# A change to a kernel

A Trainium2 kernel in raw Bass. Each change is traced through the code before it is run; then its result is given, and at the end why.

## The inputs

From the reference program:

~~~python
D_MODEL = 1024
BATCH = 1
SEQ = 512
DEPTH = 2
N_MIXERS = 3
D_FF = 2816
LN_EPS = 1e-5
ALPHA = (2 * DEPTH) ** 0.25
BETA = (8 * DEPTH) ** -0.25
GRID_W = 64
NA_HEADS = 16
NA_HEAD_DIM = D_MODEL // NA_HEADS
NA_ROWS = 8
NA_COLS = 16
NA_QB = 16
HGRN_HEAD_DIM = 128
HGRN_HEADS = D_MODEL // HGRN_HEAD_DIM
HGRN_CHUNK = 64
S5_GROUP_CH = 16
S5_STATE = 64
S5_GROUPS = D_MODEL // S5_GROUP_CH
S5_GROUP_BLOCK = 16
N_NA_LAYERS = (DEPTH + N_MIXERS - 1) // N_MIXERS
N_HGRN_LAYERS = (DEPTH + N_MIXERS - 2) // N_MIXERS
N_S5_LAYERS = (DEPTH + N_MIXERS - 3) // N_MIXERS
kernel_name = 'hybrid_na_hgrn2_s5_macaron_deepnorm_encoder'
_drawn_inputs = setup_inputs
def setup_inputs(seed: int = 0) -> dict:
    key = jax.random.key(seed)
    ks = jax.random.split(key, 24)
    d = D_MODEL
    def nrm(k, shape, s):
        return jax.random.normal(k, shape, jnp.float32) * s
    s5_shape = (N_S5_LAYERS, 2, S5_GROUPS, S5_STATE)
    n_idx = jnp.arange(S5_STATE, dtype=jnp.float32)
    return {
        'x': nrm(ks[0], (BATCH, SEQ, d), 1.0),
        'c': nrm(ks[1], (BATCH, d), 1.0),
        'ada_w': nrm(ks[2], (DEPTH, d, 9 * d), d ** -0.5),
        'ada_b': nrm(ks[3], (DEPTH, 9 * d), 0.01),
        'ln_g': 1.0 + nrm(ks[4], (DEPTH, 3, d), 0.01),
        'ln_b': nrm(ks[5], (DEPTH, 3, d), 0.01),
        'ffn_w_in': nrm(ks[6], (DEPTH, 2, d, 2 * D_FF), d ** -0.5),
        'ffn_w_out': nrm(ks[7], (DEPTH, 2, D_FF, d), BETA * D_FF ** -0.5),
        'na_w_qkv': nrm(ks[8], (N_NA_LAYERS, d, 3 * d), d ** -0.5),
        'na_rpb': nrm(ks[9], (N_NA_LAYERS, NA_HEADS, 2 * NA_ROWS - 1, 2 * NA_COLS - 1), 0.1),
        'na_w_out': nrm(ks[10], (N_NA_LAYERS, d, d), BETA * d ** -0.5),
        'hgrn_w_in': nrm(ks[11], (N_HGRN_LAYERS, d, 5 * d), d ** -0.5),
        'hgrn_lb_logits': nrm(ks[12], (2, DEPTH, d), 0.1),
        'hgrn_norm_g': 1.0 + nrm(ks[13], (N_HGRN_LAYERS, d), 0.01),
        'hgrn_w_out': nrm(ks[14], (N_HGRN_LAYERS, d, d), BETA * d ** -0.5),
        's5_a_re': -0.5 + nrm(ks[15], s5_shape, 0.01),
        's5_a_im': math.pi * n_idx + nrm(ks[16], s5_shape, 0.01),
        's5_log_dt': jax.random.uniform(ks[17], (N_S5_LAYERS, 2, S5_GROUPS), jnp.float32, math.log(1e-3), math.log(1e-1)),
        's5_b_re': nrm(ks[18], (N_S5_LAYERS, S5_GROUPS, S5_STATE, S5_GROUP_CH), (2 * S5_GROUP_CH) ** -0.5),
        's5_b_im': nrm(ks[19], (N_S5_LAYERS, S5_GROUPS, S5_STATE, S5_GROUP_CH), (2 * S5_GROUP_CH) ** -0.5),
        's5_c_re': nrm(ks[20], (N_S5_LAYERS, S5_GROUPS, S5_GROUP_CH, S5_STATE), S5_STATE ** -0.5),
        's5_c_im': nrm(ks[21], (N_S5_LAYERS, S5_GROUPS, S5_GROUP_CH, S5_STATE), S5_STATE ** -0.5),
        's5_d': nrm(ks[22], (N_S5_LAYERS, d), 1.0),
        's5_w_out': nrm(ks[23], (N_S5_LAYERS, d, 2 * d), BETA * d ** -0.5),
    }
def setup_inputs(seed=0):
    import zlib
    import numpy as np
    out = dict(_drawn_inputs(seed))
    spreads = {}
    factors = {'ada_b': 7.337, 'na_rpb': 8.0, 'hgrn_lb_logits': 8.0, 'hgrn_norm_g': 8.0}
    for name, (base, spread) in spreads.items():
        noise = np.random.default_rng([zlib.crc32(name.encode()), seed]).standard_normal(out[name].shape)
        drawn = base * np.exp(spread * noise) if base else spread * noise
        out[name] = jnp.asarray(drawn.astype(out[name].dtype))
    for name, factor in factors.items():
        out[name] = (out[name] * factor).astype(out[name].dtype)
    return out
~~~

## The kernel

This version passes the check below. Parts that the changes do not touch are left out, as marked.

~~~python
from contextlib import ExitStack
import concourse.bass as bass
from concourse import mybir
class Phase:
    def __init__(self, kind, iters, body, kt, ffn=None, layer=None, sub=None, half=None, tile0=0, mixer=None, last=False,
                 per_tile=1, ln=None):
        self.kind, self.iters, self.body, self.kt = kind, iters, body, kt
        self.ffn, self.layer, self.sub, self.half, self.tile0 = ffn, layer, sub, half, tile0
        self.mixer, self.last, self.per_tile, self.ln = mixer, last, per_tile, ln
        self.ada = None
class AdaRide:
    def __init__(self, n, ride0, layer, half0, start=0):
        self.n, self.ride0, self.layer, self.half0, self.start = n, ride0, layer, half0, start
P = 128
# ... lines 15 to 21 left out
T = 512
D = 1024
KT = D // P
F = 2816
FT = F // P
LAYERS = 2
MODS = 9
# ... lines 29 to 33 left out
HD = D // NA_HEADS
# ... lines 35 to 37 left out
KEYS = ROWS * KW
KEY_START = [0, 8, 24, 32]
# ... lines 40 to 46 left out
HG_BANK = [0, 1, 2, 0, 1]
MIX_OUT_BANK = [[0, 1, 2, 4], [5, 0, 1, 2]]
CH = 64
NCH = T // CH
HALF_PAIRS = [12, 10]
NLN = 6
PIPELINED = ("na", "hg")
# ... lines 54 to 64 stand in the diff
        self.w_hi_done = sem("w_hi_done")
        self.w_lo_done = sem("w_lo_done")
        self.unit_done = sem("unit_done")
        self.pair_free = sem("pair_free")
        self.silu_done = sem("silu_done")
# ... lines 70 to 89 left out
        self.norm_done = sem("norm_done")
        self.h_hi_done = sem("h_hi_done")
        self.h32_done = sem("h32_done")
        self.h_ready = sem("h_ready")
# ... lines 94 to 97 left out
        self.vec_mm = sem("vec_mm")
# ... lines 99 to 104 left out
        self.xt_done = sem("xt_done")
        self.ada_step = sem("ada_step")
        self.acc_out_ready = sem("acc_out_ready")
        self.ada_reduced = sem("ada_reduced")
# ... lines 109 to 174 left out
        self.boot_loaded = [sem(f"boot_loaded{s}") for s in range(8)]
        self.ada_loaded = [sem(f"ada_loaded{s}") for s in range(4)]
        self.tab_loaded = [sem(f"tab_loaded{s}") for s in range(2)]
def plan_phases():
    phases = []
    def add(**k):
        phases.append(Phase(**k))
    for ffn in range(4):
        layer, sub = ffn // 2, ffn % 2
        for half, pairs in enumerate(HALF_PAIRS):
            add(kind="in", ffn=ffn, layer=layer, sub=sub, half=half, iters=pairs // 2, body=4, kt=KT, tile0=half * HALF_PAIRS[0])
            add(kind="out", ffn=ffn, layer=layer, sub=sub, half=half, iters=KT // 2, body=4, kt=pairs // 2, tile0=half * HALF_PAIRS[0],
                last=half == 1, per_tile=2, ln=[0, 2, 3, 5][ffn])
# ... lines 188 to 195 left out
        phases[n].ada = AdaRide(m, ride - start, layer, half[layer] - start, start)
# ... lines 197 to 217 left out
def build(nc, x_in, c_in, ada_w, ada_b, ln_g, ln_b, ffn_w_in, ffn_w_out, na_w_qkv, na_rpb, na_w_out,
          hgrn_w_in, hgrn_lb_logits, hgrn_norm_g, hgrn_w_out, out):
    phases = plan_phases()
    ctx = ExitStack()
    with ctx:
        def sb(name, shape, dt=F32, where=ctx):
            return where.enter_context(nc.sbuf_tensor(name, shape, dt))
        sb("lead", [P, 96])
        x = sb("x", [P, KT, T])
        h_hi = sb("h_hi", [P, KT, T], F32R)
        h_lo = sb("h_lo", [P, KT, T], F32R)
        raw = [sb(f"raw{s}", [P, KT, P]) for s in range(4)]
        w_hi = [sb(f"w_hi{s}", [P, KT, P], F32R) for s in range(4)]
# ... lines 231 to 237 left out
        h32 = [sb(f"h32_{i}", [P, T]) for i in range(2)]
        ident = sb("ident", [P, P])
        mean_w = sb("mean_w", [P, P])
        head_w = sb("head_w", [P, P])
        one = sb("one", [P, 1])
# ... lines 243 to 245 left out
        c_silu = sb("c_silu", [P, KT])
        mods = sb("mods", [P, LAYERS, MODS, KT])
        A = sb("A", [P, NLN, KT])
        B = sb("B", [P, NLN, KT])
        M = sb("M", [P, NLN, KT])
        AG = sb("AG", [P, NLN, KT])
        AB = sb("AB", [P, NLN, KT])
        lb = sb("lb", [P, 2, KT])
        lb1 = sb("lb1", [P, 2, KT])
        small = sb("small", [P, 4, 2 * KT])
        sb("gap", [P, 112])
# ... lines 257 to 263 stand in the diff
            g_hi = sb("g_hi", [P, HALF_PAIRS[0], T], F32R, where=reg)
            g_lo = sb("g_lo", [P, HALF_PAIRS[0], T], F32R, where=reg)
# ... lines 266 to 273 stand in the diff
            ona_lo = sb("ona_lo", [P, KT, T], F32R, where=reg)
            q_sb = sb("q_sb", [P, GRID, ROWS], where=reg)
            k_sb = sb("k_sb", [P, ROWS, GRID], where=reg)
            v_win = sb("v_win", [P, CB, ROWS, KW], where=reg)
            v_key = sb("v_key", [P, CB * 2, P], where=reg)
            tab = [sb(f"tab{i}", [P, ROWS, TAB_C], where=reg) for i in range(2)]
            bias = [sb(f"bias{i}", [P, 3, KEYS], where=reg) for i in range(2)]
# ... lines 281 to 288 left out
        reg = ExitStack()
        with reg:
# ... lines 291 to 293 left out
            w_hi.append(sb("w_hi4", [P, KT, P], F32R, where=reg))
# ... lines 295 to 323 left out
        ps = ctx.enter_context(nc.psum_tensor("ps", [P, 8, 512], F32))
        S = Semaphores(lambda name: ctx.enter_context(nc.semaphore(name)))
# ... lines 326 to 332 left out
        ada = ada_w.rearrange("l (k p) n -> l k p n", p=P)
        def unit_of(ph, i, s):
            return ph.u0 + ph.body * i + s
        def source(ph, i, s):
# ... lines 337 to 346 left out
            k0 = ph.tile0 + (s % 2) * ph.kt
# ... lines 348 to 356 left out
        def drive(eng, convert, finish, end, after, ride=None):
            for n, ph in enumerate(phases):
                def steps(i):
# ... lines 360 to 385 left out
                if nxt is not None and nxt.body == 5:
                    convert(nxt, 0, 4)
        def ph_h(ph):
            return [0, 2, 3, 5][ph.ffn]
        def g_base(ph):
            return phases[ph.n - 1].p0
        @block.sync
        def _(sp):
            def load(ph, i, s):
                slot_free(sp, S.w_lo_done, ph, i, s)
                if ph.kind == "hg" and s == 4 and isinstance(i, int):
                    sp.wait_ge(S.unit_done, ph.u0)
                sp.dma_start(raw[s][:, 0:ph.kt, :], source(ph, i, s)).then_inc(S.w_loaded[s], 16)
            def ada_loads(ph, i, s):
                ride = i + ph.ada.ride0
                if not (isinstance(ride, int) and ride == 0):
                    if s == 3:
                        sp.wait_ge(S.acc_out_ready, ride + BOOT_Q)
                    else:
                        sp.wait_ge(S.ada_step, (ride - 1) * (KT - 1) + (BOOT_STEPS + 2 * s + 2))
                sp.dma_start(ada_raw[s][:], ada[ph.ada.layer, 2 * s:2 * s + 2, :, bass.ds((i + ph.ada.half0) * HM, HM)].rearrange("k p n -> p k n")
                             ).then_inc(S.ada_loaded[s], 16)
            def tab_loads(i):
                for hp in range(2):
                    if not isinstance(i, int):
                        sp.wait_ge(S.bias_done, i * 2 + hp - 1)
# ... lines 412 to 455 stand in the diff
                    sp.wait_ge(S.unit_done, ph.u0)
                    tab_loads(0)
                with sp.Fori(1, ph.iters) as i:
                    for s in range(ph.body):
                        load(ph, i, s)
                        if ph.ada is not None:
                            ada_loads(ph, i, s)
                    if ph.kind == "na":
                        tab_loads(i)
                nxt = phases[n + 1] if n + 1 < len(phases) else None
                for s in range(4):
                    if nxt is not None and s < nxt.body:
                        load(nxt, 0, s)
                    if nxt is not None and nxt.ada is not None and nxt.ada.start == 0:
                        ada_loads(nxt, 0, s)
                if nxt is not None and nxt.body == 5:
                    load(nxt, 0, 4)
            for t in range(T // P):
                sp.wait_ge(S.fin_left, t + 1)
                sp.wait_ge(S.fin_right, t + 1)
                sp.dma_start(out[0, t * P:(t + 1) * P, :], x_tok[:, t, :]).then_inc(S.out_done, 16)
            sp.wait_ge(S.out_done, 16 * (T // P))
        @block.scalar
        def _(act):
            def convert(ph, i, s):
                act.wait_ge(S.w_loaded[s], lot(ph, i, s))
                slot_free(act, S.unit_done, ph, i, s)
                nc.scalar.activation(w_hi[s][:, 0:ph.kt, :], raw[s][:, 0:ph.kt, :], ACT.Copy).then_inc(S.w_hi_done, 1)
            def finish(ph, i, s):
# ... lines 485 to 497 left out
                if ph.kind == "na":
                    if s == 0:
# ... lines 500 to 502 left out
                        nc.scalar.activation(q_sb[:, ::-1, ::-1].rearrange("p c r -> p r c"), ps[:, 0, :].rearrange("p (r c) -> p r c", r=ROWS),
                                             ACT.Copy, scale=HD ** -0.5).then_inc(S.q_ready, 1)
                        if not (isinstance(i, int) and i == 0):
                            keys_turned(i - 1)
                    if s == 2:
# ... lines 508 to 511 left out
                        for cb in range(CB):
                            k0 = KEY_START[cb]
# ... lines 514 to 521 left out
            def hgrn_step(ph, i, s):
                later = not (isinstance(i, int) and i == 0)
                bank = ps[:, HG_BANK[s], :]
                if s in (0, 1):
# ... lines 526 to 528 left out
                    nc.scalar.activation(f_sig[s][:], bank, ACT.Sigmoid).then_inc(S.ev_done, 1)
# ... lines 530 to 533 left out
                if s == 2:
# ... lines 535 to 538 left out
                    nc.scalar.activation(v_raw[:], bank, ACT.Copy).then_inc(S.ev_done, 1)
                    for d in range(2):
# ... lines 541 to 545 left out
                        nc.scalar.activation(lg[d][:], lg[d][:], ACT.Exp, scale=-1.0).then_inc(S.e2_done, 1)
                if s == 3:
# ... lines 548 to 553 left out
                    nc.scalar.activation(q_sig[:], bank, ACT.Sigmoid).then_inc(S.ev_done, 1)
# ... lines 555 to 558 left out
                if s == 4:
# ... lines 560 to 563 left out
                    nc.scalar.activation(gt_sig[:], bank, ACT.Sigmoid).then_inc(S.ev_done, 1)
# ... lines 565 to 582 left out
            def root(j, heads_gated):
                act.wait_ge(S.qs_done, heads_gated)
                act.wait_ge(S.ms_mm, j + 1)
                nc.scalar.activation(q_sig[:], ps[:, 3, :], ACT.Ln, bias=eps_col[:]).then_inc(S.lnv_done, 1)
                act.wait_ge(S.lnv_done, j + 1)
                nc.scalar.activation(q_sig[:], q_sig[:], ACT.Exp, scale=-0.5).then_inc(S.hrstd_done, 1)
            def exponent(j, hp):
                act.wait_ge(S.neg_done, j * 2 + hp + 1)
                for cb in range(CB):
                    ins = nc.scalar.activation(p_sb[hp][:, cb], p_sb[hp][:, cb], ACT.Exp,
                                               bias=p_neg[hp][:, cb:cb + 1], accum_out=p_sum[hp][:, cb:cb + 1])
# ... lines 594 to 602 left out
            def end(ph, i):
                if ph.kind == "na" and isinstance(i, int) and i == ph.iters - 1:
                    keys_turned(i)
                    second_turned(i)
                if ph.kind == "hg" and isinstance(i, int) and i == ph.iters - 1:
                    for d in range(2):
# ... lines 609 to 616 stand in the diff
                    if n * KT + k >= 2:
                        act.wait_ge(S.h_ready, n * KT + k - 1)
                    nc.scalar.activation(h32[k % 2][:], x[:, k, :], ACT.Identity, bias=B[:, n, k:k + 1],
                                         scale=A[:, n, k:k + 1]).then_inc(S.h32_done, 1)
            def after(ph, nxt):
                if ph.kind != "out" or not ph.last:
                    return
                n = ph.ln
                if nxt is not None and nxt.body > 3:
                    convert(nxt, 0, 3)
# ... lines 627 to 630 left out
                if n < NLN - 1:
                    make_h(n + 1)
                else:
                    for k in range(KT):
                        act.wait_ge(S.norm_done, (n + 1) * KT + k + 1)
                        nc.scalar.activation(x[:, k, :], x[:, k, :], ACT.Identity, bias=AB[:, n, k:k + 1],
                                             scale=AG[:, n, k:k + 1]).then_inc(S.fin_done, 1)
                    for t in range(T // P):
                        act.wait_ge(S.fin_mm, 2 * t + 1)
                        nc.scalar.activation(x_tok[:, t, 0:D // 2], ps[:, 2 * t, :], ACT.Copy).then_inc(S.fin_left, 1)
            def x_across(k):
# ... lines 642 to 668 stand in the diff
            count = {"cols": 0}
            def col(ins):
                count["cols"] += 1
                ins.then_inc(S.cols, 1)
                dve.wait_ge(S.cols, count["cols"])
            def convert(ph, i, s):
                dve.wait_ge(S.w_hi_done, unit_of(ph, i, s) + 1)
                nc.vector.tensor_tensor(w_lo[s][:, 0:ph.kt, :], raw[s][:, 0:ph.kt, :], w_hi[s][:, 0:ph.kt, :].bitcast(F32),
                                        ALU.subtract).then_inc(S.w_lo_done, 1)
            def finish(ph, i, s):
                if ph.kind == "in" and s % 2 == 1:
# ... lines 680 to 682 left out
                    nc.vector.tensor_tensor(g32[par][:], s_tmp[par][:], ps[:, s, :], ALU.mult).then_inc(S.pair_free, 1)
                    dve.wait_ge(S.pair_free, pair + 3)
                    nc.vector.tensor_scalar(g_hi[:, bass.ds(i * 2 + par, 1)], g32[par][:], 1.0, None, ALU.mult).then_inc(S.g_hi_done, 1)
# ... lines 686 to 688 left out
                if ph.kind == "out" and s % ph.per_tile == ph.per_tile - 1:
# ... lines 690 to 693 left out
                    bank = MIX_OUT_BANK[i][s] if ph.mixer is not None else 4 + j % 2
                    xo = x[:, bass.ds(tile, 1)]
                    if not ph.last:
                        if ph.ln > 0:
                            dve.wait_ge(S.x_ready, KT * ph.ln)
                        nc.vector.scalar_tensor_tensor(out=xo, in0=ps[:, bank, :], scalar=m[:, bass.ds(tile, 1)], in1=xo,
                                                       op0=ALU.mult, op1=ALU.add).then_inc(S.y_read, 1)
                    else:
# ... lines 702 to 706 left out
                        nc.vector.scalar_tensor_tensor(out=zt[j % 2][:], in0=ps[:, bank, :], scalar=m[:, bass.ds(tile, 1)],
                                                       in1=xo, op0=ALU.mult, op1=ALU.add).then_inc(S.y_read, 1)
                        dve.wait_ge(S.y_read, tile + ph.y0 + 3)
                        nc.vector.tensor_scalar(xo, zt[j % 2][:], 1.0, None, ALU.mult).then_inc(S.x_copied, 1)
# ... lines 711 to 731 left out
            def add_bias(j, hp):
# ... lines 733 to 745 left out
                nc.vector.tensor_scalar(p_neg[hp][:], p_max[hp][:], -1.0, None, ALU.mult).then_inc(S.neg_done, 1)
# ... lines 747 to 754 left out
            def attended(j):
# ... lines 756 to 759 left out
                nc.vector.tensor_scalar(ona_hi[:, bass.ds(j, 1)], zt[0][:], 1.0, None, ALU.mult).then_inc(S.o_hi_done, 1)
# ... lines 761 to 783 left out
            def hgrn_step(i, s):
# ... lines 785 to 797 left out
                if s == 3:
                    for d in range(2):
# ... lines 800 to 802 left out
                        nc.vector.tensor_tensor(kk[d][:], kk[d][:], lg[d][:], ALU.mult).then_inc(S.kk_done, 1)
# ... lines 804 to 807 left out
                    for d in range(2):
                        n = i * 2 + d
                        dve.wait_ge(S.e1_done, n + 1)
                        nc.vector.tensor_tensor(e1[d][:], q_raw[:], e1[d][:], ALU.mult).then_inc(S.qq_done, 1)
                if s == 4 and later:
                    normed(i - 1)
            def forget(i, d):
                n = i * 2 + d
                dve.wait_ge(S.ev_done, i * 5 + d + 1)
                nc.vector.tensor_scalar(f_sig[d][:], f_sig[d][:], lb1[:, d, bass.ds(i, 1)], lb[:, d, bass.ds(i, 1)],
                                        ALU.mult, ALU.add).then_inc(S.f_done, 1)
# ... lines 819 to 821 left out
                nc.vector.tensor_scalar(kk[d][:], f_sig[d][:], -1.0, 1.0, ALU.mult, ALU.add).then_inc(S.k1_done, 1)
            def decay(i, d):
# ... lines 824 to 827 left out
                nc.vector.tensor_tensor_scan(out=cum[d][:, ::step], data0=keep[d][:, ::step], data1=lg[d][:, ::step],
                                             initial=0.0, op0=ALU.mult, op1=ALU.add).then_inc(S.cum_done, 1)
# ... lines 830 to 832 left out
                last = (CH - 1) * (1 - d)
# ... lines 834 to 856 left out
            def states(j, d):
# ... lines 858 to 861 left out
                for m, ch in enumerate(order[:-1]):
# ... lines 863 to 865 left out
                    else:
                        dve.wait_ge(S.st_done, n * (NCH - 1) + m)
                        nc.vector.scalar_tensor_tensor(out=st[d][:, m], in0=st[d][:, m - 1], scalar=gam[d][:, ch:ch + 1],
                                                       in1=new, op0=ALU.mult, op1=ALU.add).then_inc(S.st_done, 1)
            def normed(j):
                dve.wait_ge(S.hrstd_done, j + 1)
                nc.vector.tensor_tensor(on[:], ps[:, 7, :], q_sig[:], ALU.mult).then_inc(S.n1_done, 1)
                dve.wait_ge(S.n1_done, j + 1)
                dve.wait_ge(S.gs_done, j + 1)
                nc.vector.scalar_tensor_tensor(out=on[:], in0=on[:], scalar=vec[:, 2, bass.ds(j, 1)], in1=gt[:],
                                               op0=ALU.mult, op1=ALU.mult).then_inc(S.n2_done, 1)
                dve.wait_ge(S.n2_done, j + 1)
                nc.vector.tensor_scalar(ohg_hi[:, bass.ds(j, 1)], on[:], 1.0, None, ALU.mult).then_inc(S.hhi_done, 1)
# ... lines 879 to 910 stand in the diff
                c0, c1 = h0 * HT, (h0 + len(rows)) * HT
                dve.wait_ge(S.ada_reduced, ph.ada.ride0 + ph.iters + BOOT_Q)
                nc.vector.tensor_tensor(mods[:, layer].rearrange("p a b -> p (a b)")[:, c0:c1],
                                        ps[:, 7, layer * MODS * KT + c0:layer * MODS * KT + c1], vec[:, layer, c0:c1],
# ... lines 915 to 926 stand in the diff
                sc = mods[:, layer, 3 * sub + 1]
                sh = mods[:, layer, 3 * sub]
                t = small[:, 2, 0:KT]
                col(nc.vector.tensor_scalar(t, sc, 1.0, None, ALU.add))
                col(nc.vector.tensor_tensor(A[:, n], g, t, ALU.mult))
                col(nc.vector.tensor_tensor(t, b, t, ALU.mult))
                col(nc.vector.tensor_tensor(B[:, n], t, sh, ALU.add))
            def scale(n, layer, sub):
                col(nc.vector.tensor_scalar(M[:, n], mods[:, layer, 3 * sub + 2], 1.0 if sub == 1 else 0.5, None, ALU.mult))
            def low_parts(n, k):
                dve.wait_ge(S.h32_done, n * KT + k + 1)
                nc.vector.tensor_tensor(h_lo[:, k, :], h32[k % 2][:], h_hi[:, k, :].bitcast(F32), ALU.subtract).then_inc(S.h_ready, 1)
            def after(ph, nxt):
                if ph.ada is not None:
                    take_mods(ph)
                    if ph.n == 0:
                        scale(0, 0, 0)
                    if ph.n == 2:
                        columns(1, 0, 1)
                        scale(1, 0, 1)
                        columns(2, 0, 2)
                        scale(2, 0, 2)
                    if ph.n == 6:
                        columns(3, 1, 0)
                        scale(3, 1, 0)
# ... lines 952 to 962 left out
                def normalise(k):
# ... lines 964 to 967 left out
                    nc.vector.tensor_tensor(x[:, k, :], x[:, k, :], ps[:, 7, :], ALU.mult).then_inc(S.norm_done, 1)
# ... lines 969 to 972 left out
                nc.vector.tensor_tensor(tok[:, 1], tok[:, 0], tok[:, 0], ALU.mult).then_inc(S.tok_done, 1)
# ... lines 974 to 992 left out
                for k in range(2, KT):
                    normalise(k)
                    if n < NLN - 1:
                        low_parts(n + 1, k - 2)
                if n < NLN - 1:
                    low_parts(n + 1, KT - 2)
                    low_parts(n + 1, KT - 1)
                else:
                    for t in range(T // P):
                        dve.wait_ge(S.fin_mm, 2 * t + 2)
                        nc.vector.tensor_copy(x_tok[:, t, D // 2:D], ps[:, 2 * t + 1, :]).then_inc(S.fin_right, 1)
            nc.vector.memset(one[:], 1.0).then_inc(S.const_done, 1)
            nc.vector.memset(eps_col[:], EPS).then_inc(S.const_done, 1)
            nc.vector.memset(mean_w[:], 1.0 / D).then_inc(S.pair_free, 2)
# ... lines 1007 to 1010 left out
            for dr in range(2):
# ... lines 1012 to 1014 left out
                col(nc.vector.tensor_tensor(mx, l0, l1, ALU.max))
                col(nc.vector.tensor_tensor(small[:, 0, dr * KT:(dr + 1) * KT], l0, mx, ALU.subtract))
                lb_in = nc.vector.tensor_tensor(small[:, 1, dr * KT:(dr + 1) * KT], l1, mx, ALU.subtract)
                if dr == 0:
# ... lines 1019 to 1056 stand in the diff
                ride_ada(phases[0], 0, s)
            drive(dve, convert, finish, end, after, ride_ada)
        @block.gpsimd
        def _(pool):
            nc.gpsimd.memset(ident[:], 0.0).then_inc(S.hconst, 1)
            pool.wait_ge(S.hconst, 1)
            nc.gpsimd.affine_select(out=ident[:], in_=ident[:], compare_op=ALU.not_equal, fill=1.0, base=0,
# ... lines 1064 to 1075 left out
            def next_residual(n):
                for k in range(KT):
                    pool.wait_ge(S.h32_done, (n + 1) * KT + k + 1)
                    nc.gpsimd.tensor_scalar(x[:, k, :], x[:, k, :], AG[:, n, k:k + 1], AB[:, n, k:k + 1],
                                            ALU.mult, ALU.add).then_inc(S.x_ready, 1)
# ... lines 1081 to 1140 left out
            def gates(i):
                later = not (isinstance(i, int) and i == 0)
                pool.wait_ge(S.ev_done, i * 5 + 4)
                nc.gpsimd.tensor_tensor(q_raw[:], q_raw[:], q_sig[:], ALU.mult).then_inc(S.qs_done, 1)
# ... lines 1145 to 1147 left out
                nc.gpsimd.tensor_tensor(gt[:], gt_raw[:], gt_sig[:], ALU.mult).then_inc(S.gs_done, 1)
                for d in range(2):
# ... lines 1150 to 1156 left out
                    nc.gpsimd.tensor_tensor(part(qg[d][:]), part(e1[d][:]),
                                            gam[d][:, lo:lo + NCH - 1].rearrange("p (a b) -> p a b", b=1).to_broadcast([P, NCH - 1, CH]),
                                            ALU.mult).then_inc(S.qg_done, 1)
# ... lines 1160 to 1192 left out
        def _(pe):
# ... lines 1194 to 1205 left out
            def first_units(ph, banks, n, free=None):
                for k in range(KT):
                    pe.wait_ge(S.h_hi_done, n * KT + k + 1)
# ... lines 1209 to 1217 left out
                for s, bank in enumerate(banks):
                    for k in range(KT):
                        if s == 0:
                            pe.wait_ge(S.h_ready, n * KT + k + 1)
                        ins = nc.tensor.matmul(ps[:, bank, :], w_hi[s][:, k, :], h_lo[:, k, :], start=False, stop=k == KT - 1)
                    ins.then_inc(S.unit_done, 1)
            def out_part(ph, s, ks, bank_free=None):
                hi, lo, ready = (ona_hi, ona_lo, S.o_ready) if ph.mixer == "na" else (ohg_hi, ohg_lo, S.ho_ready)
                bank = MIX_OUT_BANK[0][s]
# ... lines 1227 to 1236 left out
            def token_sums(bank, src, first):
                for b in range(T // P):
                    ins = nc.tensor.matmul(ps[:, bank, b:b + 1], src[:, b * P:(b + 1) * P], mean_w[:, 0:1], start=first and b == 0,
                                           stop=not first and b == T // P - 1, skip_group_check=True)
                return ins
            def spread(bank, row):
                for b in range(T // P):
                    ins = nc.tensor.matmul(ps[:, bank, b * P:(b + 1) * P], tok[:, row, b:b + 1].to_broadcast([P, P]), ident[:],
# ... lines 1245 to 1251 left out
            def keep_busy(ph, times):
                moving = ona_hi if ph.mixer == "na" else ohg_hi if ph.mixer == "hg" else g_hi
                for _ in range(times):
                    nc.tensor.matmul(ps[:, 3, :], w_hi[0][:, 0, :], moving[:, 0, :], start=True, stop=True)
            def statistics(ph):
# ... lines 1257 to 1262 left out
                pe.wait_ge(S.mean_taken, n + 1)
                spread(6, 0).then_inc(S.mean_spread, 1)
                keep_busy(ph, 1)
                pe.wait_ge(S.rstd_done, n + 1)
# ... lines 1267 to 1285 stand in the diff
                for k in range(h * HT, (h + 1) * HT):
                    if k >= 3:
                        pe.wait_ge(S.xt_done, k - 2)
# ... lines 1289 to 1308 stand in the diff
                    pe.wait_ge(S.mods_taken, ph.ada.n)
                for k in range(HT):
                    at = (i + ph.ada.half0) * HT + ph.ada.layer * MODS * KT + k
                    ins = nc.tensor.matmul(ps[:, 7, bass.ds(at, 1)], acc_out[:, k * P:(k + 1) * P], one[:], start=True, stop=True)
                ins.then_inc(S.ada_reduced, 1)
            def keys(j):
# ... lines 1315 to 1317 left out
                for w in range(CB * 2):
                    src = v_win[:, w // 2].rearrange("p a b -> p (a b)")[:, (w % 2) * P:(w % 2 + 1) * P]
                    ins = nc.tensor.transpose(ps[:, 5 + w // 4, (w % 4) * P:(w % 4 + 1) * P], src, ident[:])
# ... lines 1321 to 1330 left out
            def scores(i):
# ... lines 1332 to 1340 left out
                for cb in range(CB):
                    k0 = KEY_START[cb]
# ... lines 1343 to 1378 left out
            def hgrn(j, part):
# ... lines 1380 to 1417 left out
                if part == 3:
                    if not first:
                        pe.wait_ge(S.n1_done, j)
                    for d in range(2):
                        n = j * 2 + d
                        pe.wait_ge(S.am_ready, n + 1)
                        for b in range(T // P):
                            c = slice(b * P, (b + 1) * P)
                            nc.tensor.matmul(ps[:, 7, c], v_tok[:, c], am[d][:, c], start=d == 0 and b == 0, stop=False,
                                             skip_group_check=True)
                    for d in range(2):
# ... lines 1429 to 1431 left out
                        for m, ch in enumerate(order[1:]):
                            pe.wait_ge(S.st_done, n * (NCH - 1) + m + 1)
                            ins = nc.tensor.matmul(ps[:, 7, ch * CH:(ch + 1) * CH], st[d][:, m], qg[d][:, ch * CH:(ch + 1) * CH],
                                                   start=False, stop=d == 1 and m == NCH - 2, skip_group_check=True)
# ... lines 1436 to 1439 left out
            pe.wait_ge(S.const_done, 3)
            pe.wait_ge(S.c_in, 16 * 3)
            nc.tensor.transpose(ps[:, 6, 2 * P:2 * P + 48], vrow[0:48, 2, :], ident[0:48, 0:48]).then_inc(S.vec_mm, 1)
            pe.wait_ge(S.silu_c, 1)
            pe.wait_ge(S.small_in, 16 * 4)
# ... lines 1445 to 1471 stand in the diff
                    def units(i):
                        if ph.half == 0 and isinstance(i, int) and ph.n == 0:
                            pe.wait_ge(S.pair_free, 2)
                        elif ph.half == 0 and isinstance(i, int):
                            first_units(ph, range(4), ph_h(ph), ph.p0)
                        else:
                            for s in range(4):
                                if s % 2 == 0:
                                    pe.wait_ge(S.pair_free, i * 2 + (ph.p0 + s // 2 + 1))
                                unit(ph, i, s, s, h_hi, h_lo, None, True, True)
                        if ph.ada is not None and not (isinstance(i, int) and i < ph.ada.start):
# ... lines 1483 to 1512 left out
                if ph.kind == "na":
# ... lines 1514 to 1532 left out
                    last, nxt = ph.iters - 1, phases[ph.n + 1]
# ... lines 1534 to 1545 left out
                if ph.kind == "hg":
# ... lines 1547 to 1568 left out
                    last, nxt = ph.iters - 1, phases[ph.n + 1]
# ... lines 1570 to 1611 left out
~~~

## The check

Each version is built for the chip and then run in the instruction-level simulator with its race detector on. The run must end, and the outputs must be finite and agree with the reference within bounds. A version can fail by a data race, a semaphore race, a deadlock, NaN or inf, wrong values, a read of memory that it has not written, or a refusal by the build. The simulator fills memory that was never written with NaN and refuses most reads of bytes that still belong to an earlier tile.

## Change 1, to the kernel above

~~~diff
--- before.py
+++ after.py
@@ -54,11 +54,11 @@
 DVE_CENTRED = 4
 HM = D // 2
 HT = HM // P
-BOOT_Q = 4
-BOOT_COLS = D // BOOT_Q
-BOOT_KT = BOOT_COLS // P
-BOOT_DVE = 6
-BOOT_STEPS = BOOT_Q * (BOOT_DVE - 1)
+BOOT_K0 = [0, 4, 6, 8]
+BOOT_DVE = [8, 7, 7]
+BOOT_BASE = [0, 7, 13]
+BOOT_Q = 3
+BOOT_STEPS = 19
 X_BANK = [4, 5, 3]
 class Semaphores:
     def __init__(self, sem):
@@ -257,7 +257,7 @@
         reg = ExitStack()
         with reg:
             x_tok = sb("x_tok", [P, T // P, D], where=reg)
-            boot = [sb(f"boot{i}", [P, 2, 2, BOOT_COLS], where=reg) for i in range(8)]
+            boot = [sb(f"boot{i}", [P, D], where=reg) for i in range(8)]
             vrow = sb("vrow", [P, 3, P], where=reg)
         reg = ExitStack()
         with reg:
@@ -266,8 +266,8 @@
             s_tmp = [sb(f"s_tmp{i}", [P, T], where=reg) for i in range(2)]
             g32 = [sb(f"g32_{i}", [P, T], where=reg) for i in range(2)]
             ada_raw = [sb(f"ada_raw{i}", [P, 2, HM], where=reg) for i in range(4)]
-            acc = sb("acc", [P, HM], where=reg)
-            acc_out = sb("acc_out", [P, HM], where=reg)
+            acc = sb("acc", [P, D], where=reg)
+            acc_out = sb("acc_out", [P, D], where=reg)
         reg = ExitStack()
         with reg:
             ona_hi = sb("ona_hi", [P, KT, T], F32R, where=reg)
@@ -412,44 +412,49 @@
                     sp.dma_start(tab[hp][:].rearrange("p a b -> p (a b)"),
                                  bass.AP(tensor=table, offset=i * (2 * (RPB_R + 1) * TAB_C) + hp * (RPB_R + 1) * TAB_C,
                                          ap=[[1, QB], [TAB_C, ROWS], [1, ROWS * TAB_C]])).then_inc(S.tab_loaded[hp], 16)
-            def boot_load(q, j):
-                if q >= 2 and j == 0:
-                    sp.wait_ge(S.ada_reduced, q - 1)
-                b = (4 * q + j) % 8
-                for row in range(2):
-                    src = ada[0, 2 * j + row, :, 0:2 * D].rearrange("p (m q c) -> p m q c", m=2, q=BOOT_Q)
-                    sp.dma_start(boot[b][:, row], src[:, :, q, :]).then_inc(S.boot_loaded[b], 16)
+            def boot_load(q, row):
+                k0, k1 = BOOT_K0[q], BOOT_K0[q + 1]
+                src = ada[0, row, :, 0:2 * D].rearrange("p (m c) -> p m c", m=2)[:, :, k0 * P:k1 * P]
+                if q == 0:
+                    b, dst = row, boot[row][:]
+                else:
+                    b = (q - 1) * 4 + row // 2
+                    dst = boot[b][:, (row % 2) * HM:(row % 2 + 1) * HM]
+                    if row == 0 and q == 1:
+                        sp.wait_ge(S.ada_step, 4)
+                    elif row == 0:
+                        sp.wait_ge(S.acc_out_ready, 1)
+                sp.dma_start(dst.rearrange("p (m c) -> p m c", m=2), src).then_inc(S.boot_loaded[b], 16)
             def x_load(h):
                 c = slice(h * HM, (h + 1) * HM)
                 sp.dma_start(x_tok[:, :, c], x_in[0, :, c].rearrange("(t p) d -> p t d", p=P)).then_inc(S.x_loaded[h], 16)
             sp.dma_start(vrow[40:48, 2, :], c_in.rearrange("b (r p) -> (b r) p", p=P)).then_inc(S.c_in, 16)
             sp.dma_start(vrow[0:8, 2, :], hgrn_norm_g.rearrange("l (r p) -> (l r) p", p=P)).then_inc(S.c_in, 16)
             sp.dma_start(vrow[8:40, 2, :], hgrn_lb_logits.rearrange("a l (r p) -> (a l r) p", p=P)).then_inc(S.c_in, 16)
-            for j in range(3):
-                boot_load(0, j)
+            for row in range(4):
+                boot_load(0, row)
+            x_load(0)
             sp.dma_start(vrow[0:72, 0, :], ada_b[0].rearrange("(r p) -> r p", p=P)).then_inc(S.small_in, 16)
             sp.dma_start(vrow[0:72, 1, :], ada_b[1].rearrange("(r p) -> r p", p=P)).then_inc(S.small_in, 16)
             sp.dma_start(vrow[72:120, 0, :], ln_g.rearrange("l s (r p) -> (l s r) p", p=P)).then_inc(S.small_in, 16)
             sp.dma_start(vrow[72:120, 1, :], ln_b.rearrange("l s (r p) -> (l s r) p", p=P)).then_inc(S.small_in, 16)
-            boot_load(0, 3)
-            x_load(0)
+            for row in range(4, 8):
+                boot_load(0, row)
             load(phases[0], 0, 0)
             load(phases[0], 0, 1)
-            for j in range(4):
-                boot_load(1, j)
+            x_load(1)
+            for row in range(8):
+                boot_load(1, row)
             load(phases[0], 0, 2)
-            x_load(1)
+            load(phases[0], 0, 3)
+            for row in range(8):
+                boot_load(2, row)
             sp.wait_ge(S.tab_zero, 1)
             sp.dma_start(table[:].rearrange("h r c -> (h r) c").rearrange("(a b) c -> a (b c)", b=2), zsum[:, 0:2 * TAB_C]).then_inc(S.tab_init, 16)
-            for j in range(4):
-                boot_load(2, j)
-            load(phases[0], 0, 3)
-            for j in range(4):
-                boot_load(3, j)
+            for s in range(4):
+                ada_loads(phases[0], 0, s)
             sp.wait_ge(S.tab_init, 16)
             sp.dma_start(table[:, 0:RPB_R, 16:16 + RPB_C], na_rpb[0]).then_inc(S.tab_in, 16)
-            for s in range(4):
-                ada_loads(phases[0], 0, s)
             for n, ph in enumerate(phases):
                 if ph.kind == "na":
                     sp.wait_ge(S.tab_in, 16)
@@ -609,8 +614,8 @@
                         hgrn_keys(i, d)
                     square(i)
                     root(i, ph.iters)
-            def make_h(n, ks=range(KT)):
-                for k in ks:
+            def make_h(n):
+                for k in range(KT):
                     act.wait_ge(S.norm_done, n * KT + k + 1)
                     nc.scalar.activation(h_hi[:, k, :], x[:, k, :], ACT.Identity, bias=B[:, n, k:k + 1],
                                          scale=A[:, n, k:k + 1]).then_inc(S.h_hi_done, 1)
@@ -642,27 +647,33 @@
                 act.wait_ge(S.xt_mm, k + 1)
                 nc.scalar.activation(x[:, k, :], ps[:, X_BANK[k % 3], :], ACT.Copy, scale=ALPHA).then_inc(S.xt_done, 1)
             def boot_h(q):
-                act.wait_ge(S.xt_done, BOOT_KT * (q + 1))
-                make_h(0, range(BOOT_KT * q, BOOT_KT * (q + 1)))
+                ks = range(BOOT_K0[q], BOOT_K0[q + 1])
+                act.wait_ge(S.xt_done, ks[-1] + 1)
+                for k in ks:
+                    act.wait_ge(S.norm_done, k + 1)
+                    nc.scalar.activation(h_hi[:, k, :], x[:, k, :], ACT.Identity, bias=B[:, 0, k:k + 1],
+                                         scale=A[:, 0, k:k + 1]).then_inc(S.h_hi_done, 1)
+                for k in ks:
+                    if k >= 2:
+                        act.wait_ge(S.h_ready, k - 1)
+                    nc.scalar.activation(h32[k % 2][:], x[:, k, :], ACT.Identity, bias=B[:, 0, k:k + 1],
+                                         scale=A[:, 0, k:k + 1]).then_inc(S.h32_done, 1)
             act.wait_ge(S.vec_done, 1)
             nc.scalar.activation(c_silu[:], ps[:, 6, 2 * P + 40:2 * P + 48], ACT.Silu).then_inc(S.silu_c, 1)
             act.wait_ge(S.lb_act, 1)
             nc.scalar.activation(small[:, 0], small[:, 0], ACT.Exp)
             nc.scalar.activation(small[:, 1], small[:, 1], ACT.Exp).then_inc(S.lb_act, 1)
-            x_across(0)
-            x_across(1)
+            for k in range(4):
+                x_across(k)
             convert(phases[0], 0, 0)
+            convert(phases[0], 0, 1)
             boot_h(0)
-            x_across(2)
-            x_across(3)
-            convert(phases[0], 0, 1)
-            boot_h(1)
-            convert(phases[0], 0, 2)
             for k in range(4, KT):
                 x_across(k)
+            convert(phases[0], 0, 2)
+            convert(phases[0], 0, 3)
+            boot_h(1)
             boot_h(2)
-            convert(phases[0], 0, 3)
-            boot_h(3)
             drive(act, convert, finish, end, after)
         @block.vector
         def _(dve):
@@ -879,32 +890,35 @@
                 dve.wait_ge(S.hhi_done, j + 1)
                 nc.vector.tensor_tensor(ohg_lo[:, bass.ds(j, 1)], on[:], ohg_hi[:, bass.ds(j, 1)].bitcast(F32),
                                         ALU.subtract).then_inc(S.ho_ready, 1)
-            def ada_steps(slot, steps, k, w, row, last, arrived):
+            def ada_steps(slot, steps, k, w, row, last, arrived, width=HM):
                 dve.wait_ge(*arrived)
                 if k == 0:
                     if not (isinstance(slot, int) and slot == 0):
                         dve.wait_ge(S.acc_out_ready, slot)
-                    nc.vector.tensor_scalar(acc[:], w, c_silu[:, row:row + 1], None, ALU.mult).then_inc(S.ada_step, 1)
+                    nc.vector.tensor_scalar(acc[:, 0:width], w, c_silu[:, row:row + 1], None, ALU.mult).then_inc(S.ada_step, 1)
                     return
                 dve.wait_ge(S.ada_step, steps + k)
                 if k < last:
-                    nc.vector.scalar_tensor_tensor(out=acc[:], in0=w, scalar=c_silu[:, row:row + 1], in1=acc[:],
+                    nc.vector.scalar_tensor_tensor(out=acc[:, 0:width], in0=w, scalar=c_silu[:, row:row + 1], in1=acc[:, 0:width],
                                                    op0=ALU.mult, op1=ALU.add).then_inc(S.ada_step, 1)
                     return
                 if not (isinstance(slot, int) and slot == 0):
                     dve.wait_ge(S.ada_reduced, slot)
-                nc.vector.scalar_tensor_tensor(out=acc_out[:], in0=w, scalar=c_silu[:, row:row + 1], in1=acc[:],
+                nc.vector.scalar_tensor_tensor(out=acc_out[:, 0:width], in0=w, scalar=c_silu[:, row:row + 1], in1=acc[:, 0:width],
                                                op0=ALU.mult, op1=ALU.add).then_inc(S.acc_out_ready, 1)
             def ride_ada(ph, i, s):
                 ride = i + ph.ada.ride0
                 for k in (2 * s, 2 * s + 1):
                     ada_steps(ride + BOOT_Q, ride * (KT - 1) + BOOT_STEPS, k, ada_raw[s][:, k % 2, :], k, KT - 1,
                               (S.ada_loaded[s], ride * 16 + 16))
-            def boot_steps(q):
-                for k in range(BOOT_DVE):
-                    b = (4 * q + k // 2) % 8
-                    ada_steps(q, q * (BOOT_DVE - 1), k, boot[b][:, k % 2].rearrange("p m c -> p (m c)"), k, BOOT_DVE - 1,
-                              (S.boot_loaded[b], 32 * (q // 2 + 1)))
+            def boot_steps(q, rows):
+                for k in rows:
+                    if q == 0:
+                        w, width, arrived = boot[k][:], D, (S.boot_loaded[k], 16)
+                    else:
+                        b = (q - 1) * 4 + k // 2
+                        w, width, arrived = boot[b][:, (k % 2) * HM:(k % 2 + 1) * HM], HM, (S.boot_loaded[b], 48)
+                    ada_steps(q, BOOT_BASE[q], k, w, k, BOOT_DVE[q] - 1, arrived, width)
             def take_mods(ph):
                 rows = range(ph.ada.start, ph.iters)
                 layer, h0 = ph.ada.layer, ph.ada.half0 + ph.ada.start
@@ -915,12 +929,12 @@
                                         ALU.add).then_inc(S.mods_taken, 1)
                 dve.wait_ge(S.mods_taken, ph.ada.n + 1)
             def boot_columns(q):
-                c = slice(q * BOOT_KT, (q + 1) * BOOT_KT)
+                c = slice(BOOT_K0[q], BOOT_K0[q + 1])
                 dve.wait_ge(S.ada_reduced, q + 1)
                 col(nc.vector.tensor_tensor(mods[:, 0, 0:2, c], ps[:, 7, 0:2 * KT].rearrange("p (m k) -> p m k", k=KT)[:, :, c],
                                             vec[:, 0, 0:2 * KT].rearrange("p (m k) -> p m k", k=KT)[:, :, c], ALU.add))
                 col(nc.vector.tensor_scalar(A[:, 0, c], mods[:, 0, 1, c], 1.0, 1.0 / ALPHA, ALU.add, ALU.mult))
-                nc.vector.tensor_copy(B[:, 0, c], mods[:, 0, 0, c]).then_inc(S.norm_done, BOOT_KT)
+                nc.vector.tensor_copy(B[:, 0, c], mods[:, 0, 0, c]).then_inc(S.norm_done, BOOT_K0[q + 1] - BOOT_K0[q])
             def columns(n, layer, sub):
                 g = vec[:, 0, 72 + (n - 1) * KT:72 + n * KT]
                 b = vec[:, 1, 72 + (n - 1) * KT:72 + n * KT]
@@ -1019,38 +1033,38 @@
                     col(lb_in)
             lb_in.then_inc(S.lb_act, 1)
             dve.wait_ge(S.silu_c, 1)
-            boot_steps(0)
+            boot_steps(0, range(8))
             dve.wait_ge(S.vec_mm, 2)
             for t in range(2):
                 ins = nc.vector.tensor_copy(vec[:, t, 0:120], ps[:, 6, t * P:t * P + 120])
             ins.then_inc(S.vec_done, 1)
             dve.wait_ge(S.vec_done, 2)
-            boot_columns(0)
             dve.wait_ge(S.lb_act, 2)
             col(nc.vector.tensor_tensor(small[:, 2], small[:, 0], small[:, 1], ALU.add))
             col(nc.vector.reciprocal(small[:, 3], small[:, 2]))
             col(nc.vector.tensor_tensor(lb[:].rearrange("p a b -> p (a b)"), small[:, 1], small[:, 3], ALU.mult))
             col(nc.vector.tensor_scalar(lb1[:], lb[:], -1.0, 1.0, ALU.mult, ALU.add))
             convert(phases[0], 0, 0)
+            boot_columns(0)
+            convert(phases[0], 0, 1)
             low_parts(0, 0)
             low_parts(0, 1)
-            convert(phases[0], 0, 1)
-            boot_steps(1)
-            boot_columns(1)
+            boot_steps(1, range(0, 4))
             low_parts(0, 2)
             low_parts(0, 3)
+            boot_steps(1, range(4, 7))
             convert(phases[0], 0, 2)
+            boot_columns(1)
+            convert(phases[0], 0, 3)
+            boot_steps(2, range(0, 4))
+            low_parts(0, 4)
+            low_parts(0, 5)
+            boot_steps(2, range(4, 7))
             col(nc.vector.tensor_scalar(AG[:], vec[:, 0, 72:120].rearrange("p (a b) -> p a b", b=KT), ALPHA, None, ALU.mult))
             col(nc.vector.tensor_scalar(AB[:], vec[:, 1, 72:120].rearrange("p (a b) -> p a b", b=KT), ALPHA, None, ALU.mult))
             col(nc.vector.tensor_copy(AG[:, NLN - 1], vec[:, 0, 112:120]))
             col(nc.vector.tensor_copy(AB[:, NLN - 1], vec[:, 1, 112:120]))
-            boot_steps(2)
             boot_columns(2)
-            low_parts(0, 4)
-            low_parts(0, 5)
-            convert(phases[0], 0, 3)
-            boot_steps(3)
-            boot_columns(3)
             low_parts(0, 6)
             low_parts(0, 7)
             for s in range(4):
@@ -1267,19 +1281,19 @@
                 spread(7, 3).then_inc(S.rstd_spread, 1)
                 keep_busy(ph, 9)
             def reduce_boot(q):
+                k0, n = BOOT_K0[q], BOOT_K0[q + 1] - BOOT_K0[q]
+                column = lambda k: (k // n) * KT + k0 + k % n
+                if q > 0:
+                    b = (q - 1) * 4 + 3
+                    pe.wait_ge(S.boot_loaded[b], 48)
+                    pe.wait_ge(S.norm_done, k0)
+                    for k in range(2 * n):
+                        nc.tensor.matmul(ps[:, 7, column(k):column(k) + 1], boot[b][:, HM + k * P:HM + (k + 1) * P], c_silu[:, KT - 1:KT],
+                                         start=k == 0, stop=False, skip_group_check=True)
                 pe.wait_ge(S.acc_out_ready, q + 1)
-                column = lambda k: (k // BOOT_KT) * KT + q * BOOT_KT + k % BOOT_KT
-                for k in range(2 * BOOT_KT):
-                    nc.tensor.matmul(ps[:, 7, column(k):column(k) + 1], acc_out[:, k * P:(k + 1) * P], one[:], start=k == 0, stop=False,
-                                     skip_group_check=True)
-                b = (4 * q + BOOT_DVE // 2) % 8
-                pe.wait_ge(S.boot_loaded[b], 32 * (q // 2 + 1))
-                for row in range(BOOT_DVE, KT):
-                    for k in range(2 * BOOT_KT):
-                        w = boot[b][:, row - BOOT_DVE, k // BOOT_KT, (k % BOOT_KT) * P:(k % BOOT_KT + 1) * P]
-                        last = row == KT - 1 and k == 2 * BOOT_KT - 1
-                        ins = nc.tensor.matmul(ps[:, 7, column(k):column(k) + 1], w, c_silu[:, row:row + 1], start=False, stop=last,
-                                               skip_group_check=True)
+                for k in range(2 * n):
+                    ins = nc.tensor.matmul(ps[:, 7, column(k):column(k) + 1], acc_out[:, k * P:(k + 1) * P], one[:],
+                                           start=q == 0 and k == 0, stop=k == 2 * n - 1, skip_group_check=True)
                 ins.then_inc(S.ada_reduced, 1)
             def x_turned(h):
                 pe.wait_ge(S.x_loaded[h], 16)
@@ -1289,20 +1303,24 @@
                     for t in range(T // P):
                         ins = nc.tensor.transpose(ps[:, X_BANK[k % 3], t * P:(t + 1) * P], x_tok[:, t, k * P:(k + 1) * P], ident[:])
                     ins.then_inc(S.xt_mm, 1)
-            def boot_unit(s, ks):
+            def boot_high(s, ks):
                 pe.wait_ge(S.w_lo_done, s + 1)
                 for k in ks:
                     pe.wait_ge(S.h_hi_done, k + 1)
                     nc.tensor.matmul(ps[:, s, :], w_hi[s][:, k, :], h_hi[:, k, :], start=k == 0, stop=False)
                     nc.tensor.matmul(ps[:, s, :], w_lo[s][:, k, :], h_hi[:, k, :], start=False, stop=False)
+            def boot_low(s, ks):
                 for k in ks:
                     pe.wait_ge(S.h_ready, k + 1)
                     ins = nc.tensor.matmul(ps[:, s, :], w_hi[s][:, k, :], h_lo[:, k, :], start=False, stop=k == KT - 1)
                 if ks[-1] == KT - 1:
                     ins.then_inc(S.unit_done, 1)
-            def boot_busy(bank, times):
+            def boot_idle(times):
                 for _ in range(times):
-                    nc.tensor.matmul(ps[:, bank, :], w_hi[0][:, 0, :], h_hi[:, 0, :], start=True, stop=True)
+                    nc.tensor.matmul(ps[:, 6, 3 * P:4 * P], ident[:], ident[:], start=True, stop=True)
+            def boot_busy(times):
+                for _ in range(times):
+                    nc.tensor.matmul(ps[:, 6, :], w_hi[0][:, 0, :], w_hi[0][:, 0:4, :], start=True, stop=True)
             def reduce_ada(ph, i):
                 pe.wait_ge(S.acc_out_ready, i + ph.ada.ride0 + BOOT_Q + 1)
                 if ph.ada.n > 0:
@@ -1445,27 +1463,32 @@
             for t in range(2):
                 ins = nc.tensor.transpose(ps[:, 6, t * P:t * P + 120], vrow[0:120, t, :], ident[0:120, 0:120])
             ins.then_inc(S.vec_mm, 1)
+            x_turned(0)
+            boot_idle(12)
             reduce_boot(0)
-            x_turned(0)
-            boot_unit(0, range(0, 2))
-            boot_unit(1, range(0, 2))
             pe.wait_ge(S.vec_done, 2)
-            boot_busy(6, 6)
+            pe.wait_ge(S.w_hi_done, 1)
+            boot_busy(6)
+            boot_high(0, range(0, 4))
+            boot_high(1, range(0, 4))
+            x_turned(1)
+            for s in range(2):
+                boot_low(s, range(0, 4))
+            boot_busy(4)
             reduce_boot(1)
-            boot_busy(6, 6)
-            boot_unit(0, range(2, 4))
-            boot_unit(1, range(2, 4))
-            x_turned(1)
-            boot_unit(2, range(0, 4))
+            boot_high(2, range(0, 4))
+            for s in range(3):
+                boot_high(s, range(4, 6))
+            pe.wait_ge(S.xt_done, KT)
+            boot_high(3, range(0, 6))
+            boot_low(2, range(0, 4))
+            boot_low(3, range(0, 4))
             reduce_boot(2)
-            boot_busy(6, 10)
-            for s in range(3):
-                boot_unit(s, range(4, 6))
-            reduce_boot(3)
-            pe.wait_ge(S.xt_done, KT)
-            boot_unit(3, range(0, 6))
             for s in range(4):
-                boot_unit(s, range(6, 8))
+                boot_low(s, range(4, 6))
+            for s in range(4):
+                boot_high(s, range(6, 8))
+                boot_low(s, range(6, 8))
             h_uses = 0
             for ph in phases:
                 if ph.kind == "in":
~~~

### Trace

1. The diff, hunk by hunk.
 - Constants: three unequal boot quarters, `BOOT_K0 = [0, 4, 6, 8]`, `BOOT_Q = 3`, `BOOT_STEPS = 19`.
 - `boot` becomes eight `[P, D]` tiles; `acc` and `acc_out` grow from HM to D columns.
 - SP: new `boot_load(q, row)` and a new load order (`boot_loaded`, `ada_step`, `acc_out_ready`).
 - ACT: `make_h` loses `ks`; `boot_h` is inlined; the boot order changes.
 - DVE: `ada_steps` gains `width`; `boot_steps` takes rows; `boot_columns` uses uneven slices; the boot order changes.
 - PE: `reduce_boot` (bank 7) is rewritten; `boot_unit` splits into `boot_high` and `boot_low` (banks 0 to 3); `boot_idle` is new (bank 6, columns 384:512); `boot_busy` uses bank 6; the boot order changes.

2. Space and overlay. Each `boot` tile stays 4096 bytes. The boot region is 16384 + 32768 + 1536 = 50688 bytes. In the FFN region `g_hi` and `g_lo` take 49152, `s_tmp` and `g32` run to 57344, `ada_raw` to 73728, `acc` to 77824 and `acc_out` to 81920. Does the early use of `acc` or `ada_raw` hit `boot`? No: both start past 50688. `g_hi`, `g_lo` and `s_tmp` do overlay it, but they are written from `finish`, behind `unit_done`, which PE raises after all its boot reads. Growth is 4 KiB; the full total cannot be formed because tile lines are left out.

3. Boot loads. For q=0 each row fills `boot[row]`, 2 x 512 columns, and its semaphore reaches 16. For q=1 the rows go to b = 0..3, two halves of 2 x 256 columns, giving 16 + 32 = 48. For q=2, b = 4..7 likewise. Can q=1 overwrite unread rows? `sp.wait_ge(S.ada_step, 4)` means steps 0 to 3, the readers of boot 0..3, have finished. For q=2, `sp.wait_ge(S.acc_out_ready, 1)` follows row 7. The waits for 16 have passed before those later increments are issued, and 48 is the full total, so the Trainium skill's DMA warning about partial counts from two transfers on one semaphore does not bite. This closes.

4. Step counts. q=0 has 8 rows: seven `ada_step` increments and one `acc_out_ready`. q=1 and q=2 have 7 rows each: six increments. Bases 0, 7, 13 and total 19 agree. The first ride has slot 3, steps 19 and `acc_out_ready` at least 3. `ada_loads` at ride 1, s=0 waits for 0*7 + 19 + 2 = 21, that is, both rows of slot 0 consumed. `acc_out` is rewritten for q=1 only after `ada_reduced` 1, and for q=2 after 2. This closes.

5. `reduce_boot`. For q=0, n=4 and the columns are 0..3 and 8..11; k=0 has start and the others overwrite on cleared bits. For q=1, n=2 and the columns are 4, 5, 12, 13; row 7 comes from `boot[3][:, HM + ...]` with start at k=0, then `acc_out` adds onto set bits. Rows 0..6 on DVE plus row 7 on PE make eight. For q=2 row 7 lies in `boot[7]`. Does the early start in bank 7 meet DVE reading q-1 there? `pe.wait_ge(S.norm_done, k0)` waits for 4, then 6, reached by the last instruction of `boot_columns(q-1)`, after its PSUM read has been waited for by `col`. This closes.

6. Cycles in the boot order. PE `reduce_boot(0)` needs only `boot_steps(0)`. DVE `boot_columns(0)` follows it. ACT `boot_h(0)` needs `norm_done` 4; its h32 at k=3 needs `h_ready` 2, given by `low_parts` 0 and 1. PE `x_turned(1)` at k=7 needs `xt_done` 5, from ACT after `boot_h(0)`. DVE `convert` 2 needs `w_hi_done` 3, after ACT's last `x_across`. PE `boot_low` over 0..3 needs `h_ready` 4, which DVE supplies before `boot_columns(1)`. `boot_high(3, ...)` needs `w_lo_done` 4, from `convert` 3 before `boot_steps(2)`. `reduce_boot(2)` needs `acc_out_ready` 3, and `boot_h(2)` at k=6 needs `h_ready` 5. No cycle is found.

7. Accumulation in banks 0 to 3. `boot_high` starts at k=0 once per bank and `boot_low` never starts. Bank 3 held x tiles 2 and 5; `pe.wait_ge(S.xt_done, KT)` precedes `boot_high(3, ...)`. Bank 4 for k=3 waits for `xt_done` 1. Each unit gets hi·hi, lo·hi and hi·lo for k 0..7, then `unit_done`. This closes.

8. `boot_busy` writes all of bank 6 from `w_hi[0]`. `pe.wait_ge(S.w_hi_done, 1)` covers the operand and `pe.wait_ge(S.vec_done, 2)` covers the earlier readers of bank 6. Its moving operand is 4 x 128 = 512 columns, one bank. This closes as printed.

9. `boot_idle(12)` writes `ps[:, 6, 3 * P:4 * P]`. Who else uses bank 6 then? DVE runs `boot_steps(0, range(8))`, then `dve.wait_ge(S.vec_mm, 2)`, then `nc.vector.tensor_copy(vec[:, t, 0:120], ps[:, 6, t * P:t * P + 120])`. The columns, 0..119 and 128..247, are disjoint from 384..511, but bank and partitions are the same. The Trainium skill's PSUM page states that a TensorE write and a VectorE read of one bank and quadrant collide even at disjoint columns.

10. Is there an order between them? On PE the sequence is the transposes with `vec_mm`, `x_turned(0)`, `boot_idle(12)`, `reduce_boot(0)`, and only then `pe.wait_ge(S.vec_done, 2)`. `x_turned(0)` waits for `x_loaded[0]` and, at k=3, `xt_done` 1. ACT gives that after `vec_done` 1 and `lb_act` 1, not after the copies, which raise `vec_done` to 2. The other direction: from `silu_c` on, DVE's waits before the copies are `silu_c`, `boot_loaded`, `ada_step` and `vec_mm` 2, and PE's last `vec_mm` increment precedes `boot_idle`. So neither direction is ordered.

11. Could timing hide it? Rows 4..7 load after `x_load(0)`, so `boot_idle` may often finish before the copies. However, PE fills the time until `acc_out_ready`, and DVE copies directly after that step, so the two stand next to each other. Elsewhere the kernel orders this bank as a whole: ACT waits for `vec_done` 1 before its own columns, and PE waits for `silu_c` before transposing into others. The old `boot_busy(6, 6)` stood behind `vec_done` 2.

12. Weighing. Slots, counts, columns and accumulation close, and no deadlock appears. The one fault is the unordered pair on bank 6: `boot_idle` writing while DVE may copy `vec`. No value is wrong where the times happen to miss each other, so a checker that compares only bytes or actual overlap could let it through. The forecast is a data race by PSUM bank conflict.

Verdict before the run: it fails with a data race (chance of passing: 30 in 100).

### Result

The version failed with a data race.

~~~text
PsumBankConflict: PSUM bank conflict (core 0): DVE READ(ps) and the earlier PE WRITE(ps) both use PSUM bank 6, partitions 0-31, and nothing orders them: the earlier instruction is PE instruction #31 and engine DVE is only synchronized with PE instructions through #3.
Prior Instruction I-7133 :  PE Matmult out=[dt.float32@ps_set+3456:[[4096, 128], [1, 128]]] in=[dt.float32@ident_set:[[128, 128], [1, 128]], dt.float32@ident_set:[[128, 128], [1, 128]]] start_tensor_calc=True stop_tensor_calc=True tile_size=(128, 128) tile_position=(0, 0) 
Current Instruction I-3316 : DVE TensorCopy wait:S[vec_mm]>=2 out=[dt.float32@vec_set:[[384, 128], [1, 120]]] in=[dt.float32@ps_set+3072:[[4096, 128], [1, 120]]] 
~~~

## Trying a fix

Steps 9 and 10 found it. PE `#31` is the last matmul of `boot_idle(12)`; PE `#3` carries the last `vec_mm` increment. Offsets 3456 and 3072 are columns 384 and 0 of bank 6. A repair needs an unread bank; waiting for `vec_done` would postpone the fill past `boot_steps(0, range(8))`.

~~~diff
--- before.py
+++ after.py
@@ -1318,5 +1318,5 @@
             def boot_idle(times):
                 for _ in range(times):
-                    nc.tensor.matmul(ps[:, 6, 3 * P:4 * P], ident[:], ident[:], start=True, stop=True)
+                    nc.tensor.matmul(ps[:, 7, 3 * P:4 * P], ident[:], ident[:], start=True, stop=True)
             def boot_busy(times):
                 for _ in range(times):
~~~

In bank 7 the first printed reader is `boot_columns(0)`, behind `ada_reduced` 1, which PE raises after `boot_idle` and `reduce_boot(0)`. The latter starts with `start=True` at k=0, so bits left by the fill are cleared. No count or space changes. `boot_busy` in bank 6 already follows `vec_done` 2. The remaining risk is a use of bank 7 in left-out lines, or a later fault that this stop hid. Chance of passing: 86 in 100.

The patched version passed the check.

The pass confirms that the dummy matmuls of `boot_idle`, still unordered against the `vec` copies, no longer share a PSUM bank with them, and that no second fault appears in the simulator; the patched version was not run on a chip. An unread bank was more than a repair needs: to end the conflict, the bank must only have no access by another engine that is unordered against the fill, and bank 7 is read later by `boot_columns(0)`. Placing the fill behind `pe.wait_ge(S.vec_done, 2)` would also remove the conflict, but would take the fill out of the place that the change gave it. The patch cures the fault with no wait added and gives up nothing of the change: `boot_idle(12)` still stands before `reduce_boot(0)`, free to run beside the copies. No other printed place needs the same mend.

## Why change 1 failed

The rule that decides is the PSUM page's in the Trainium skill: order engines by bank and quadrant, not by address. In the kernel before the change, the bank 6 dummies came after `pe.wait_ge(S.vec_done, 2)`.

A run on a chip can go wrong: the page measures a TensorE write overlapping a VectorE read in one bank and quadrant raising `PSUM_COLLISION` with wrong data read, disjoint columns included. Whether the two overlap in time on a given run: not run.

The trace in hindsight. The forecast was right, by the right cause. Steps 9 and 10 decided it, and both hold. Step 1 misnames one hunk: `boot_h` stays a function, and it is the loop of `make_h` that is written out inside it, split in two. Step 6 says too little of `reduce_boot(0)`: its own wait needs only `boot_steps(0)`, but PE reaches it after `x_turned(0)`, so it also needs `x_loaded[0]` and `xt_done` 1; ACT gives the latter before its first `convert`, so no cycle follows. Step 11 guessed at timing; the message reports missing order, so how closely the two stand in time does not decide the check. The passing run bears out steps 2 to 8 for the simulator: loads, counts, columns and the boot order stand unchanged in the patched version. Step 2 could not form the space total, and steps 6 and 8 rest on printed lines only; PE lines 1436 to 1439, just before `pe.wait_ge(S.const_done, 3)`, are left out, while from that wait to the `vec_mm` transposes nothing is. The verdict named no second fault, and none showed.

To carry over. When any instruction that touches PSUM is added or moved ahead of a wait, check every other engine's reads and writes in each bank and quadrant that it touches: each pair needs an order, or different banks or quadrants, since disjoint columns give no protection.
